# A change to a kernel

A Trainium2 kernel in Tile for eight cores. Each change is traced through the code before it is run; then its result is given, and at the end why.

## The inputs

From the reference program:

~~~python
D_MODEL = 2048
BATCH = 1
SEQ = 512
DEPTH = 2
MIX_WIDTH = 2048
CONV_WIDTH = 1024
CONV_KERNEL = 31
MOBA_HEADS = 8
MOBA_HEAD_DIM = 128
MOBA_WIDTH = MOBA_HEADS * MOBA_HEAD_DIM
MOBA_BLOCK = 256
MOBA_TOPK = 3
MOBA_QCHUNK = 32
EVEN_IN = 3 * CONV_WIDTH + 4 * MOBA_WIDTH
DSA_HEADS = 16
DSA_HEAD_DIM = 128
DSA_WIDTH = DSA_HEADS * DSA_HEAD_DIM
Q_LORA = 512
KV_LORA = 256
IDX_HEADS = 16
IDX_DIM = 64
DSA_TOPK_MAX = 256
DSA_QCHUNK = 128
ODD_IN = Q_LORA + KV_LORA + IDX_DIM + IDX_HEADS + DSA_WIDTH
N_EVEN = (DEPTH + 1) // 2
N_ODD = DEPTH // 2
EPS = 1e-6
kernel_name = 'hybrid_conformer_moba_dsa_block'
_drawn_inputs = setup_float32
def setup_float32(seed: int = 0) -> dict:
    key = jax.random.key(0)
    ks = jax.random.split(key, 24)
    f32 = jnp.float32
    out_mult = (2.0 * DEPTH) ** -0.5
    def w(k, shape, fan_in, mult=1.0):
        return jax.random.normal(k, shape, f32) * (mult * fan_in ** -0.5)
    def gain(k, shape):
        return 1.0 + 0.02 * jax.random.normal(k, shape, f32)
    def bias(k, shape):
        return 0.02 * jax.random.normal(k, shape, f32)
    return {
        'x': jax.random.normal(ks[0], (BATCH, SEQ, D_MODEL), f32),
        'even_norm': gain(ks[1], (N_EVEN, D_MODEL)),
        'even_w_in': w(ks[2], (N_EVEN, D_MODEL, EVEN_IN), D_MODEL),
        'even_b_glu': bias(ks[3], (N_EVEN, 2 * CONV_WIDTH)),
        'even_w_dw': w(ks[4], (N_EVEN, CONV_KERNEL, CONV_WIDTH), CONV_KERNEL),
        'even_b_dw': bias(ks[5], (N_EVEN, CONV_WIDTH)),
        'even_conv_ln_g': gain(ks[6], (N_EVEN, CONV_WIDTH)),
        'even_conv_ln_b': bias(ks[7], (N_EVEN, CONV_WIDTH)),
        'even_w_pw': w(ks[8], (N_EVEN, CONV_WIDTH, CONV_WIDTH), CONV_WIDTH),
        'even_b_pw': bias(ks[9], (N_EVEN, CONV_WIDTH)),
        'even_w_out': w(ks[10], (N_EVEN, MIX_WIDTH, D_MODEL), MIX_WIDTH, out_mult),
        'odd_norm': gain(ks[11], (N_ODD, D_MODEL)),
        'odd_w_in': w(ks[12], (N_ODD, D_MODEL, ODD_IN), D_MODEL),
        'odd_q_norm': gain(ks[13], (N_ODD, Q_LORA)),
        'odd_w_qb': w(ks[14], (N_ODD, Q_LORA, DSA_WIDTH), Q_LORA),
        'odd_kv_norm': gain(ks[15], (N_ODD, KV_LORA)),
        'odd_w_uk': w(ks[16], (N_ODD, DSA_HEADS, DSA_HEAD_DIM, KV_LORA), DSA_HEAD_DIM),
        'odd_w_uv': w(ks[17], (N_ODD, DSA_HEADS, KV_LORA, DSA_HEAD_DIM), KV_LORA),
        'odd_w_iq': w(ks[18], (N_ODD, Q_LORA, IDX_HEADS * IDX_DIM), Q_LORA),
        'odd_ik_ln_g': gain(ks[19], (N_ODD, IDX_DIM)),
        'odd_ik_ln_b': bias(ks[20], (N_ODD, IDX_DIM)),
        'odd_w_out': w(ks[21], (N_ODD, DSA_WIDTH, D_MODEL), DSA_WIDTH, out_mult),
        'final_norm': gain(ks[22], (D_MODEL,)),
    }
def setup_float32(seed=0):
    import zlib
    import numpy as np
    out = dict(_drawn_inputs(seed))
    spreads = {}
    factors = {'even_norm': 8.0,
     'even_b_glu': 8.0,
     'even_b_dw': 8.0,
     'even_conv_ln_g': 8.0,
     'even_conv_ln_b': 8.0,
     'even_b_pw': 8.0,
     'odd_norm': 6.607,
     'odd_q_norm': 8.0,
     'odd_kv_norm': 8.0,
     'odd_ik_ln_g': 8.0,
     'odd_ik_ln_b': 8.0,
     'final_norm': 2.824}
    for name, (base, spread) in spreads.items():
        noise = np.random.default_rng([zlib.crc32(name.encode()), seed]).standard_normal(out[name].shape)
        drawn = base * np.exp(spread * noise) if base else spread * noise
        out[name] = jnp.asarray(drawn.astype(out[name].dtype))
    for name, factor in factors.items():
        out[name] = (out[name] * factor).astype(out[name].dtype)
    return out
def setup_inputs():
    return {k: jnp.asarray(v).astype(jnp.bfloat16) for k, v in setup_float32(0).items()}
~~~

## The kernel

This version passes the check below. Parts that the changes do not touch are left out, as marked.

~~~python
from contextlib import ExitStack
from concourse import bass, mybir
from concourse.kernels.custom_comms.mesh import tile_mesh_alltoall_device
from concourse.libnrt import PhysicalAddress, logical_to_physical_core_id
from concourse.replica_groups import get_dma_mask_from_physical
F32 = mybir.dt.float32
BF = mybir.dt.bfloat16
F16 = mybir.dt.float16
I32 = mybir.dt.int32
AF = mybir.ActivationFunctionType
OP = mybir.AluOpType
AX = mybir.AxisListType
G8 = [list(range(8))]
T, D, P = 512, 2048, 128
EPS = 1e-6
NEG = -1.0e30
TOPK = 128
NI = 4
SC = 128.0 ** -0.5
def input_shard_spec():
    return {}
def kernel(tc, ins, outs):
    nc = tc.nc
    out = outs[0]
    x = ins["x"]
    w1 = ins["even_w_in"]
    w2 = ins["odd_w_in"]
    pid = nc.partition_id()
    ds = bass.ds
    def own(n, base=0):
        return ds(pid * n + base, n)
    with ExitStack() as st:
        sb = st.enter_context(tc.sbuf_pool(name="sb", bufs=1))
        wk = st.enter_context(tc.sbuf_pool(name="wk", bufs=2))
        ps = st.enter_context(tc.psum_pool(name="ps", bufs=4))
        pt = st.enter_context(tc.psum_pool(name="pt", bufs=2))
        st.enter_context(tc.manual_schedule(engines={mybir.EngineType.PE}))
        def acc():
            return ps.tile([P, 512], F32, name="acc", tag="acc")
        def small(shape, dt=F32):
            return pt.tile(shape, dt, name="sm", tag="sm")
        def tpb(shape, dt=BF):
            return pt.tile(shape, dt, name="tp", tag="tp")
        def tmp(tag, shape=None, dt=F32):
            return wk.tile(shape or [P, 512], dt, name="t" + tag, tag=tag)
        streams = iter(range(64))
        def allgather(d, s, pat):
            with tc.collective(replica_groups=G8, shared_outs=[d], sems=1, stream="x%d" % next(streams)) as cc:
                (sem,) = cc.sems
                inc = cc.remote_dma_broadcast_einops(d, s, remote_sem=sem, repeat=pat)
                cc.wait_inc(sem, inc, acquire=[d])
        def gather0(d, s):
            with tc.collective(replica_groups=G8, shared_outs=[d], sems=1, stream="x%d" % next(streams)) as cc:
                (sem,) = cc.sems
                for arm in tc.SwitchCoreId([mybir.EngineType.Pool], n=128):
                    rank = arm.logical % 8
                    phys = [logical_to_physical_core_id(arm.logical - rank + i, arm.node_id_4) for i in range(8)]
                    masks = [get_dma_mask_from_physical(p, phys[0]) for p in phys]
                    if rank == 0:
                        cc.wait_entry_barrier(synchronizes=[d])
                        cc.wait_inc(sem, sum(bin(m).count("1") for m in masks[1:]), acquire=[d])
                    else:
                        root = PhysicalAddress.from_phys(phys[0], node_id=arm.node_id_4)
                        cc.remote_dma(d[:, rank - 1, :], s, remote_sem=sem, pid=root.pnc, routing_id=root.rid,
                                      dma_engine_mask=masks[rank])
        def a2a(d, s):
            tile_mesh_alltoall_device(tc, d, s, replica_groups=G8, stream="x%d" % next(streams))
        wz = sb.tile([P, P], BF, name="wz")
        nc.vector.memset(wz[:], 0.0)
        wza = sb.tile([P, 1], F32, name="wza")
        nc.scalar.activation(wza[:], wz[:, 0:1], AF.Tanh)
        wzp = tpb([P, P], F32)
        for _ in range(27):
            nc.tensor.matmul(wzp[:], lhsT=wz[:], rhs=wz[:], start=True, stop=True)
        idf = sb.tile([P, P], F32, name="idf")
        nc.gpsimd.memset(idf[:], 0.0)
        nc.gpsimd.affine_select(out=idf[:], in_=idf[:], compare_op=OP.not_equal, fill=1.0, base=0,
                                pattern=[[-1, P]], channel_multiplier=1)
        idb = sb.tile([P, P], BF, name="idb")
        nc.vector.tensor_copy(idb[:], idf[:])
        vga = sb.tile([16, P], BF, name="vga")
        nc.sync.dma_start(out=vga[:], in_=ins["even_norm"][0, :].rearrange("(k p) -> k p", p=P))
        vec = sb.tile([P, P], BF, name="vec")
        nc.vector.memset(vec[:], 0.0)
        vcv = sb.tile([P, P], BF, name="vcv")
        nc.vector.memset(vcv[:], 0.0)
        xr = sb.tile([P, 4, 4, 512], BF, name="xr", tag="A")
        wa = sb.tile([P, 16, 2, P], BF, name="wa", tag="E")
        for c0, n in ((0, 256), (256, 256), (512, 512), (1024, 512), (1536, 512)):
            c = c0 // 512
            nc.sync.dma_start(out=xr[:, c, :, c0 % 512:c0 % 512 + n],
                              in_=x[0, :, c0:c0 + n].rearrange("(t p) f -> p t f", p=P))
            for j in range(2):
                nc.sync.dma_start(out=wa[:, c0 // P:(c0 + n) // P, j, :],
                                  in_=w1[0, c0:c0 + n, own(P, j * 1024)].rearrange("(k p) f -> p k f", p=P))
        GO, QN, KN, LG, LB, BP, IG, IB = 0, 16, 20, 22, 30, 38, 46, 47
        DW, B0, B1, BD = 0, 31, 32, 33
        def vrow(name, c0, n):
            nc.gpsimd.dma_start(out=vec[c0:c0 + n, :], in_=ins[name][0, :].rearrange("(k p) -> k p", p=P))
        nc.gpsimd.dma_start(out=vcv[B0:B0 + 1, :], in_=ins["even_b_glu"][0:1, own(P)])
        nc.gpsimd.dma_start(out=vcv[B1:B1 + 1, :], in_=ins["even_b_glu"][0:1, own(P, 1024)])
        nc.gpsimd.dma_start(out=vcv[DW:DW + 31, :], in_=ins["even_w_dw"][0, :, own(P)])
        nc.gpsimd.dma_start(out=vcv[BD:BD + 1, :], in_=ins["even_b_dw"][0:1, own(P)])
        vrow("even_conv_ln_g", LG, 8)
        vrow("even_conv_ln_b", LB, 8)
        vrow("even_b_pw", BP, 8)
        vrow("odd_norm", GO, 16)
        vrow("odd_q_norm", QN, 4)
        vrow("odd_kv_norm", KN, 2)
        nc.gpsimd.dma_start(out=vec[IG:IG + 1, 0:64], in_=ins["odd_ik_ln_g"][0:1, :])
        nc.gpsimd.dma_start(out=vec[IB:IB + 1, 0:64], in_=ins["odd_ik_ln_b"][0:1, :])
        wr = sb.tile([P, 5, 16, P], BF, name="wr", tag="B")
        for j, base in enumerate((5120, 4096, 3072, 6144, 2048)):
            nc.sync.dma_start(out=wr[:, j, :, :],
                              in_=w1[0, :, own(P, base)].rearrange("(k p) f -> p k f", p=P))
        xown = sb.tile([64, 2048], BF, name="xown", tag="XO")
        nc.sync.dma_start(out=xown[:], in_=x[0, own(64), :])
        wpw = sb.tile([P, 8, 1024], BF, name="wpw", tag="A")
        nc.sync.dma_start(out=wpw[:], in_=ins["even_w_pw"][0, :, :].rearrange("(k p) f -> p k f", p=P))
        wo = {}
        def wo_load(tag, k0, n, behind=None):
            w_ = sb.tile([P, n, 2048], BF, name="wo" + tag, tag=tag)
            if behind is not None:
                nc.gpsimd.tensor_copy(w_[0:1, 0, 0:1], behind)
            nc.sync.dma_start(out=w_[:], in_=ins["even_w_out"][0, k0 * P:(k0 + n) * P, :].rearrange("(k p) f -> p k f", p=P))
            for i in range(n):
                wo[k0 + i] = w_[:, i, :]
        wo_load("W0", 8, 4)
        wo_load("W1", 12, 4)
        idh = sb.tile([P, P], F16, name="idh")
        nc.vector.tensor_copy(idh[:], idf[:])
        nidb = sb.tile([P, P], BF, name="nidb")
        nc.vector.tensor_scalar(nidb[:], idf[:], NEG, None, OP.mult)
        onesf = sb.tile([P, P], F32, name="onesf")
        nc.vector.memset(onesf[:], 1.0)
        nhalf = sb.tile([P, 8], F32, name="nhalf")
        nc.vector.memset(nhalf[:], -0.5)
        cau = sb.tile([P, P], BF, name="cau")
        nc.gpsimd.memset(cau[:], 0.0)
        nc.gpsimd.affine_select(out=cau[:], in_=cau[:], compare_op=OP.is_ge, fill=1.0, base=0,
                                pattern=[[1, P]], channel_multiplier=-1)
        band = sb.tile([64, 960], F32, name="band", tag="PT")
        nc.gpsimd.memset(band[:], 0.0)
        nc.gpsimd.affine_select(out=band[:], in_=band[:], compare_op=OP.is_ge, fill=NEG, base=448,
                                pattern=[[-1, 960]], channel_multiplier=1)
        cb = sb.tile([P, 512], F32, name="cb")
        nc.gpsimd.memset(cb[64:128, :], 0.0)
        nc.gpsimd.tensor_copy(cb[0:64, :], band[:, ds(448 - pid * 64, 512)])
        steps = sb.tile([P, NI, 6], F32, name="steps")
        sgn = sb.tile([P, 5], F32, name="sgn")
        for i in range(NI):
            w = 5.0 ** -(i + 1)
            for h in range(2):
                hs = slice(64 * h, 64 * h + 64)
                nc.gpsimd.memset(steps[hs, i, 0:1], (1 + h) * w)
                nc.gpsimd.memset(steps[hs, i, 1:2], -(3 + h) * w)
            nc.gpsimd.memset(steps[:, i, 2:3], 0.0)
            nc.gpsimd.memset(steps[:, i, 3:4], w)
            nc.gpsimd.memset(steps[:, i, 4:5], -w)
            nc.gpsimd.memset(steps[:, i, 5:6], w * (1.0 - 2.0 ** -18))
        for i, v_ in enumerate((1.0, -1.0, 1.0, float(TOPK), float(2 * TOPK - T))):
            nc.gpsimd.memset(sgn[:, i:i + 1], v_)
        id2 = sb.tile([P, 64], F32, name="id2")
        nc.gpsimd.tensor_copy(id2[0:64, :], idf[0:64, 0:64])
        nc.gpsimd.tensor_copy(id2[64:128, :], idf[64:128, 64:128])
        iota8 = sb.tile([64, 8], F32, name="iota8")
        for i in range(8):
            nc.gpsimd.memset(iota8[:, i:i + 1], float(i))
        gap_ = tpb([P, 16])
        nc.tensor.transpose(gap_[:], vga[:], idb[0:16, 0:16])
        vg = sb.tile([P, 16], F32, name="vg")
        nc.vector.tensor_copy(vg[:], gap_[:])
        def bcast(v4, dst_ps, nt=4, np=P):
            for t in range(nt):
                nc.tensor.matmul(dst_ps[:, t * np:(t + 1) * np], lhsT=v4[:, t:t + 1].broadcast_to([np, P]),
                                 rhs=idf[0:np, 0:np], start=True, stop=True)
        def rsqrt(dst, src, n, np=P):
            nc.gpsimd.tensor_tensor(dst, src, nhalf[0:np, 0:n], OP.pow)
        def split(hi, lo, src):
            nc.scalar.copy(hi, src)
            nc.vector.tensor_tensor(lo, src, hi, OP.subtract)
        xh = sb.tile([P, 16, 512], BF, name="xh", tag="C")
        xl = sb.tile([P, 16, 512], BF, name="xl", tag="D")
        sq = sb.tile([P, 4, 4], F32, name="sq")
        one = sb.tile([P, 4], F32, name="one")
        sqat = (2, 4, 6, 9)
        av, ag = acc(), acc()
        tps = {}
        def x_t(k):
            tps[k] = tp = (tpb if k % 2 else small)([P, 512], BF)
            for t in range(4):
                nc.tensor.transpose(tp[:, t * P:(t + 1) * P], xr[:, k // 4, t, k % 4 * P:(k % 4 + 1) * P], idb[:])
        def x_m(k):
            tp = tps.pop(k)
            nc.scalar.activation(xh[:, k, :], tp[:], AF.Copy, scale=vg[:, k:k + 1])
            nc.vector.scalar_tensor_tensor(xl[:, k, :], tp[:], vg[:, k:k + 1], xh[:, k, :], OP.mult, OP.subtract)
            if k in sqat:
                b_ = sqat.index(k)
                nc.vector.tensor_tensor(one[:, b_:b_ + 1], xh[:, k, 0:1], xh[:, k, 0:1], OP.is_equal)
                for t in range(4):
                    junk = tmp("junk", [P, 512], BF)
                    if t % 2:
                        nc.scalar.activation(junk[:], xr[:, b_, t, :], AF.Square, scale=one[:, b_:b_ + 1],
                                             accum_out=sq[:, t, b_:b_ + 1])
                    else:
                        nc.vector.scalar_tensor_tensor(junk[:], xr[:, b_, t, :], one[:, b_:b_ + 1], xr[:, b_, t, :],
                                                       OP.mult, OP.mult, accum_out=sq[:, t, b_:b_ + 1])
            for j, a in enumerate((av, ag)):
                nc.tensor.matmul(a[:], lhsT=wa[:, k, j, :], rhs=xh[:, k, :], start=(k == 0), stop=False)
# ... lines 210 to 219 left out
        ms = sb.tile([P, 4], F32, name="ms")
        nc.vector.tensor_reduce(ms[:], sq[:], AX.X, OP.add)
        nc.vector.tensor_scalar(ms[:], ms[:], 1.0 / D, EPS, OP.mult, OP.add)
        rs1 = sb.tile([P, 4], F32, name="rs1")
        rsqrt(rs1[:], ms[:], 4)
        rsh = sb.tile([P, 2, 4], BF, name="rsh")
# ... lines 226 to 228 left out
        def proj(j, a=None, k0=0, k1=16):
            a = acc() if a is None else a
            for k in range(k0, k1):
                nc.tensor.matmul(a[:], lhsT=wr[:, j, k, :], rhs=xh[:, k, :], start=(k == 0), stop=False)
                nc.tensor.matmul(a[:], lhsT=wr[:, j, k, :], rhs=xl[:, k, :], start=False, stop=(k == 15))
            return a
# ... lines 235 to 240 left out
        r1 = sb.tile([P, 512], F32, name="r1", tag="R")
# ... lines 242 to 244 left out
        vc = sb.tile([P, P], F32, name="vc")
        nc.vector.tensor_copy(vc[:], vcp[:])
        def ccol(i):
            return vc[:, i:i + 1]
        hb1 = sb.tile([P, 1], F32, name="hb1")
        nc.vector.tensor_scalar(hb1[:], ccol(B1), 0.5, None, OP.mult)
        dwh = sb.tile([P, 31], F32, name="dwh")
        nc.vector.tensor_scalar(dwh[:], vc[:, DW:DW + 31], 0.5, None, OP.mult)
        u = sb.tile([P, 542], F32, name="u", tag="U")
# ... lines 254 to 263 left out
        vT = sb.tile([P, 512], F32, name="vT", tag="vT")
        nc.vector.tensor_tensor(vT[:], pv[:], r1[:], OP.mult)
        pk = proj(1)
        kT = sb.tile([P, 512], F32, name="kT", tag="kT")
        nc.vector.tensor_tensor(kT[:], pk[:], r1[:], OP.mult)
        y = sb.tile([P, 512], F32, name="y", tag="Y")
        yb_ = sb.tile([P, 512], F32, name="yb_", tag="gat")
# ... lines 271 to 279 left out
        yt = sb.tile([P, 8, 64], F32, name="yt", tag="yt")
# ... lines 281 to 284 left out
        wqb = sb.tile([P, 4, 256], BF, name="wqb")
        nc.sync.dma_start(out=wqb[:], in_=ins["odd_w_qb"][0, :, own(256)].rearrange("(k p) f -> p k f", p=P))
        wuk = sb.tile([P, 2, 256], BF, name="wuk")
        nc.sync.dma_start(out=wuk[:], in_=ins["odd_w_uk"][0, own(2), :, :].rearrange("h d c -> d h c"))
        wuv = sb.tile([P, 2, 2, P], BF, name="wuv")
        nc.sync.dma_start(out=wuv[:].rearrange("p h c d -> p (h c) d"),
                          in_=ins["odd_w_uv"][0, own(2), :, :].rearrange("h (c p) d -> p (h c) d", p=P))
        fnb = sb.tile([P, 256], BF, name="fnb")
        nc.sync.dma_start(out=fnb[:], in_=ins["final_norm"][own(256)].unsqueeze(0).broadcast_to([P, 256]))
        pq = proj(2)
        qT = sb.tile([P, 512], F32, name="qT", tag="qT")
# ... lines 296 to 299 left out
        vn = sb.tile([P, 4, P], F32, name="vn", tag="vn")
# ... lines 301 to 303 left out
        vt = sb.tile([P, P], F32, name="vt")
        nc.vector.tensor_copy(vt[:], vp[:])
        def col(i, n=P):
            return vt[0:n, i:i + 1]
        def vb(c0, n, w=64):
            return vt[:, c0:c0 + n].unsqueeze(2).broadcast_to([P, n, w])
        bph = sb.tile([P, 8], F32, name="bph")
        nc.vector.tensor_scalar(bph[:], vt[:, BP:BP + 8], 0.5, None, OP.mult)
        def gate2(a, r, dst):
            z = tmp("f32a")
            nc.vector.tensor_tensor(z[:], a[:], r, OP.mult)
            t_ = tmp("f32b")
            nc.scalar.activation(t_[:], z[:], AF.Tanh, scale=0.5)
            nc.vector.scalar_tensor_tensor(dst, t_[:], 1.0, z[:], OP.add, OP.mult)
        pbg = proj(3, None, 0, 2)
        pes = []
        for t in range(4):
            s = acc()
            w = (t + 1) * P
            nc.tensor.matmul(s[:, 0:w], lhsT=qT[:, t * P:(t + 1) * P], rhs=kT[:, 0:w], start=True, stop=False,
                             skip_group_check=True)
            nc.tensor.matmul(s[:, t * P:w], lhsT=cau[:], rhs=nidb[:], start=False, stop=True, skip_group_check=True)
            mx = wk.tile([P, 1], F32, name="mx", tag="mx")
            nc.vector.tensor_reduce(mx[:], s[:, 0:w], AX.X, OP.max, negate=True)
            pe = sb.tile([P, w], F32, name="pe%d" % t, tag=("pe0", "yas", "pe2", "ybr")[t])
            sm = wk.tile([P, 1], F32, name="smm", tag="smm")
            nc.scalar.activation(pe[:], s[:, 0:w], AF.Exp, bias=mx[:], accum_out=sm[:])
            nc.vector.reciprocal(sm[:], sm[:])
            nc.vector.tensor_scalar(pe[:], pe[:], sm[:], None, OP.mult)
            pes.append(pe)
        pbg = proj(3, pbg, 2, 11)
        with tc.high_priority(offset=150):
            yt2 = tmp("f32b", [P, 8, 64])
            nc.scalar.activation(yt2[:], yt[:], AF.Square)
            yr = sb.tile([P, 2, 64], F32, name="yr")
            for i, s_ in enumerate((yt, yt2)):
                nc.vector.tensor_reduce(yr[:, i, :], s_[:].rearrange("p r q -> p q r"), AX.X, OP.add)
            ys = small([64, 2])
            for i in range(2):
                nc.tensor.matmul(ys[:, i:i + 1], lhsT=yr[:, i, :], rhs=onesf[:, 0:1], start=True, stop=True)
            mu = sb.tile([64, 2], F32, name="mu")
            nc.vector.tensor_scalar(mu[:], ys[:], 1.0 / 1024, None, OP.mult)
            va = sb.tile([64, 2], F32, name="va")
# ... lines 347 to 349 left out
            cf1 = sb.tile([64, 2], F32, name="cf1")
# ... lines 351 to 353 left out
        with tc.high_priority(offset=150):
# ... lines 355 to 364 left out
            hh = sb.tile([P, 8, 2, 64], BF, name="hh", tag="hh")
            split(hh[:, :, 0, :], hh[:, :, 1, :], hf[:])
        PT = sb.tile([P, 4, 512], F32, name="PT", tag="PT")
        for t in range(4):
            tp = (small if t % 2 else tpb)([P, 4, P], F32)
            for kt in range(t + 1):
                nc.tensor.transpose(tp[:, kt, :], pes[t][:, kt * P:(kt + 1) * P], idf[:])
            nc.scalar.copy(PT[:, 0:t + 1, t * P:(t + 1) * P], tp[:, 0:t + 1, :])
        gb = sb.tile([P, 512], F32, name="gb", tag="g0")
        gate2(pbg, r1[:], gb[:])
        pag = proj(4)
        ga = sb.tile([P, 512], F32, name="ga", tag="g1")
        gate2(pag, r1[:], ga[:])
        gat = sb.tile([P, 8, 64], F32, name="gat", tag="gat")
        a2a(gat[:], ga[:].rearrange("p (s q) -> p s q", s=8))
        w2a = sb.tile([P, 8, 848], BF, name="w2a", tag="C")
        w2b = sb.tile([P, 8, 848], BF, name="w2b", tag="D")
        wlt = sb.tile([P, 10240], BF, name="wlt", tag="B")
# ... lines 383 to 397 left out
        ybs = sb.tile([P, 8, 2, 64], BF, name="ybs", tag="ybs")
        split(ybs[:, :, 0, :], ybs[:, :, 1, :], yf[:].rearrange("p (s q) -> p s q", s=8))
        ybr = sb.tile([P, 8, 2, 64], BF, name="ybr", tag="ybr")
# ... lines 401 to 410 left out
        yas = sb.tile([P, 8, 2, 64], BF, name="yas", tag="yas")
# ... lines 412 to 419 left out
        x2 = sb.tile([64, 2048], F32, name="x2", tag="PT")
        ssx = sb.tile([64, 4], F32, name="ssx")
        xx = sb.tile([64, 2, 8, 2, 256], BF, name="xx", tag="W0")
        xhs = sb.tile([P, 16, 64], BF, name="xhs", tag="yt")
        xall = sb.tile([P, 2, 8, 8, 64], BF, name="xall", tag="W1")
        def x2_m(c):
            for r in range(8):
                nc.tensor.matmul(xa[c][:], lhsT=yas[:, r, :, :].rearrange("p h q -> p (h q)"),
                                 rhs=wo[r][:, c * 512:(c + 1) * 512], start=False, stop=(r == 7))
        def x2_e(c):
            cs = slice(c * 512, (c + 1) * 512)
            lo_ = tmp("f32b", [64, 512])
            nc.scalar.copy(lo_[:], xa[c][64:128, :])
            nc.vector.tensor_tensor(x2[:, cs], xa[c][0:64, :], lo_[:], OP.add)
        xgs = {}
        def x2_t(c):
            xp = (small if c % 2 else tpb)([P, 4, 64], F32)
            for k in range(4):
                nc.tensor.transpose(xp[:, k, :], x2[:, (4 * c + k) * P:(4 * c + k + 1) * P], idf[0:64, 0:64])
            xgs[c] = xg = tmp("f32a", [P, 4, 64])
            nc.vector.tensor_tensor(xg[:], xp[:], vb(GO + 4 * c, 4), OP.mult)
        def x2_s(c):
            ks = slice(4 * c, 4 * c + 4)
            split(xo[:, ks, 0, :], xo[:, ks, 1, :], xgs[c][:])
            nc.scalar.copy(xhs[:, ks, :], xgs[c][:])
            if c % 2:
                g = c // 2
                allgather(xall[:, g, :, :, :].rearrange("p r k q -> p r (k q)"),
                          xhs[:, 8 * g:8 * g + 8, :].rearrange("p k q -> p (k q)"), "R p f -> S p R f")
        def x2_o(c):
            cs = slice(c * 512, (c + 1) * 512)
            junk = tmp("junk", [P, 512], BF)
            nc.scalar.activation(junk[0:64, :], x2[:, cs], AF.Square, accum_out=ssx[:, c:c + 1])
            xv = x2[:, cs].rearrange("q (s f) -> q s f", s=2)
            nc.gpsimd.tensor_copy(xx[:, 0, 2 * c:2 * c + 2, 0, :], xv)
            nc.gpsimd.tensor_tensor(xx[:, 0, 2 * c:2 * c + 2, 1, :], xv, xx[:, 0, 2 * c:2 * c + 2, 0, :], OP.subtract)
        z = sb.tile([64, 848], F32, name="z")
        zs = {}
        def z_m(c0, c1, k0, k1):
            if c0 not in zs:
                zs[c0] = acc()
            for k in range(k0, k1):
                w_ = (w2a if k < 8 else w2b)[:, k % 8, :]
                nc.tensor.matmul(zs[c0][:, 0:c1 - c0], lhsT=xo[:, k, :, :].rearrange("p h q -> p (h q)"), rhs=w_[:, c0:c1],
                                 start=(k == 0), stop=(k == 15))
        def z_e(c0, c1):
            zl = tmp("f32b", [64, 512])
            nc.scalar.copy(zl[:, 0:c1 - c0], zs[c0][64:128, 0:c1 - c0])
            nc.vector.tensor_tensor(z[:, c0:c1], zs[c0][0:64, 0:c1 - c0], zl[:, 0:c1 - c0], OP.add)
        gps = [acc(), None]
        def gate_mm(h, k0, k1):
            if gps[h] is None:
                gps[h] = acc()
            for k in range(k0, k1):
                nc.tensor.matmul(gps[h][:], lhsT=w2g[:, k, h * P:(h + 1) * P], rhs=xall[:, k // 8, :, k % 8, :],
                                 start=(k == 0), stop=(k == 15))
        AD = {mybir.EngineType.DVE, mybir.EngineType.Activation}
        with tc.manual_schedule(engines=AD), tc.high_priority(offset=400):
# ... lines 478 to 500 left out
            tsv = sb.tile([64, 5], F32, name="tsv")
            nc.vector.tensor_reduce(tsv[:, 4:5], ssx[:], AX.X, OP.add)
            vv = sb.tile([64, 4], F32, name="vv")
            nc.vector.tensor_scalar(vv[:, 3:4], tsv[:, 4:5], 1.0 / D, EPS, OP.mult, OP.add)
            ex = sb.tile([64, 1], F32, name="ex")
# ... lines 506 to 509 left out
            jk = tmp("junk", [P, 512], BF)
            nc.scalar.activation(jk[0:64, 0:64], z[:, 768:832], AF.Square, accum_out=tsv[:, 2:3])
            nc.scalar.activation(jk[0:64, 64:320], z[:, 512:768], AF.Square, accum_out=tsv[:, 1:2])
            nc.vector.tensor_reduce(tsv[:, 3:4], z[:, 768:832], AX.X, OP.add)
            ikm = sb.tile([64, 2], F32, name="ikm")
            nc.vector.tensor_scalar(ikm[:, 0:1], tsv[:, 3:4], 1.0 / 64, None, OP.mult)
# ... lines 516 to 519 left out
            iwv = sb.tile([P, 8], F32, name="iwv")
# ... lines 521 to 523 left out
            tc4 = sb.tile([64, 4], F32, name="tc4")
# ... lines 525 to 527 left out
            iwa = sb.tile([P, 8], F32, name="iwa")
            nc.scalar.activation(iwa[:], iwv[:], AF.Abs)
            iws = sb.tile([P, 8], F32, name="iws")
            nc.scalar.activation(iws[:], iwv[:], AF.Sign)
            zn = sb.tile([64, 256], F32, name="zn", tag="XO")
            nc.gpsimd.tensor_scalar(zn[:], z[:, 512:768], tc4[:, 1:2], None, OP.mult)
            ikn = sb.tile([64, 64], F32, name="ikn")
# ... lines 535 to 538 left out
            cqs = sb.tile([P, 2, 4, 64], BF, name="cqs", tag="hh")
# ... lines 540 to 542 left out
            ikf = sb.tile([64, 64], F32, name="ikf")
            nc.vector.tensor_scalar(ikf[:], ikp[:], col(IG, 64), col(IB, 64), OP.mult, OP.add)
            iks = sb.tile([P, 2, 64], BF, name="iks")
# ... lines 546 to 548 left out
            cqg = sb.tile([P, 4, 64], F32, name="cqg", tag="gat")
            nc.vector.tensor_tensor(cqg[:], cqp[:], vb(QN, 4), OP.mult)
            nc.vector.tensor_tensor(iks[0:64, 1, :], ikf[:], iks[0:64, 0, :], OP.subtract)
            ika = sb.tile([P, 8, 2, 64], BF, name="ika", tag="kT")
# ... lines 553 to 555 left out
        iq2 = sb.tile([P, 8, 2, 64], BF, name="iq2", tag="vT")
        iqps = {}
        def iq_m(g, l):
            if l == 0:
                iqps[g] = small([P, 4, 64])
            for m in range(4):
                for k in range(4):
                    nc.tensor.matmul(iqps[g][:, m, :], lhsT=wiq[:, k, (4 * g + m) * P:(4 * g + m + 1) * P],
                                     rhs=cqs[:, l, k, :], start=(m == 0 and k == 0 and l == 0),
                                     stop=(k == 3 and l == 1), skip_group_check=True)
        def iq_e(g):
            ms_ = slice(4 * g, 4 * g + 4)
            srcs = [iqps[g][h * 64:(h + 1) * 64, :, :] for h in range(2)]
            for h in range(2):
                nc.scalar.copy(iq2[0:64, ms_, h, :], srcs[h])
            for h in range(2):
                nc.vector.tensor_tensor(iq2[64:128, ms_, h, :], srcs[h], iq2[0:64, ms_, h, :], OP.subtract)
        st.enter_context(tc.manual_schedule(engines=AD))
        with tc.high_priority(offset=400):
# ... lines 575 to 583 left out
            jk = tmp("junk", [P, 512], BF)
            nc.scalar.activation(jk[0:64, :], z[:, 0:512], AF.Square, accum_out=tsv[:, 0:1])
            nc.vector.scalar_tensor_tensor(vv[:, 0:1], tsv[:, 0:1], 1.0 / 512, ex[:], OP.mult, OP.add)
            rsqrt(tc4[:, 0:1], vv[:, 0:1], 1, 64)
            latk = sb.tile([P, 2, 64], F16, name="latk")
            for k in range(2):
                nc.scalar.activation(latk[:, k, :], lnp[:, k, :], AF.Copy, scale=col(KN + k))
            latka = sb.tile([P, 8, 2, 64], F16, name="latka", tag="g1")
            allgather(latka[:].rearrange("p r k q -> p r (k q)"), latk[:].rearrange("p k q -> p (k q)"), "R p f -> S p R f")
            lata = sb.tile([P, 8, 4, 64], F16, name="lata", tag="PT")
            r2a = sb.tile([P, 8, 64], F32, name="r2a", tag="R")
            rbs = sb.tile([P, 2, 64], F32, name="rbs")
            r2o = sb.tile([P, 64], F32, name="r2o")
            lat = sb.tile([P, 4, 64], F16, name="lat")
            def lat_m():
                rb = tpb([P, 2, 64], F32)
                for i, c in enumerate((0, 3)):
                    bcast(tc4[:, c:c + 1], rb[:, i, :], 1, 64)
                nc.scalar.copy(rbs[:], rb[:])
                nc.gpsimd.tensor_tensor(lat[:], cqg[:], rbs[:, 0:1, :].broadcast_to([P, 4, 64]), OP.mult)
                allgather(lata[:].rearrange("p r k q -> p r (k q)"), lat[:].rearrange("p k q -> p (k q)"), "R p f -> S p R f")
                nc.gpsimd.tensor_copy(r2o[:], rbs[:, 1, :])
                allgather(r2a[:], r2o[:], "R p f -> S p R f")
            sacc = sb.tile([P, 512], F32, name="sacc", tag="Y")
            rl4 = sb.tile([P, 4, 512], F32, name="rl4", tag="W2")
            for m in range(8):
# ... lines 610 to 616 left out
                if m == 0:
                    nc.vector.scalar_tensor_tensor(sacc[:], rl, iws[:, 0:1], cb[:], OP.mult, OP.add)
                else:
                    nc.vector.scalar_tensor_tensor(sacc[:], rl, iws[:, m:m + 1], sacc[:], OP.mult, OP.add)
                if m == 3:
                    lat_m()
            gts = []
            for h in range(2):
                gts.append(sb.tile([P, 512], F32, name="go%d" % h, tag="g%d" % h))
            zgs = []
            def gate_z(h):
                zg = tmp("f32b")
                zgs.append(zg)
                nc.vector.tensor_tensor(zg[:], gps[h][:], r2a[:].rearrange("p r q -> p (r q)"), OP.mult)
                nc.scalar.activation(gts[h][:], zg[:], AF.Tanh, scale=0.5)
            def gate_g(h):
                nc.vector.scalar_tensor_tensor(gts[h][:], gts[h][:], 1.0, zgs[h][:], OP.add, OP.mult)
            dsa = sb.tile([P, 7168], F16, name="dsa", tag="D")
# ... lines 635 to 637 left out
            kvn = sb.tile([P, 4, 256], F16, name="kvn", tag="yt")
            qd = sb.tile([P, 2, 512], F16, name="qd", tag="yas")
# ... lines 640 to 648 left out
            def q_a(h):
                a = acc()
                for k in range(4):
                    nc.tensor.matmul(a[:], lhsT=wqb[:, k, h * P:(h + 1) * P], rhs=lata[:, :, k, :], start=(k == 0), stop=(k == 3))
                qas.append(a)
            def q_d(h):
                nc.scalar.mul(qd[:, h, :], qas[h][:], SC)
            def q_b(h):
                for c in range(2):
                    qbs[h, c] = b = acc()
                    nc.tensor.matmul(b[:], lhsT=wuk[:, h, c * P:(c + 1) * P], rhs=qd[:, h, :], start=True, stop=True)
            def q_l(h, c):
                nc.scalar.copy(ql[:, h, c, :], qbs[h, c][:])
# ... lines 662 to 671 left out
            sc2 = sb.tile([P, 512], F32, name="sc", tag="qT")
# ... lines 673 to 675 left out
            gm = sb.tile([P, P], F32, name="gm")
            nc.vector.tensor_reduce(gm[:], sc2[:].rearrange("q (c p) -> q p c", c=4), AX.X, OP.max)
            lo = sb.tile([P, 1], F32, name="lo")
            nc.vector.tensor_reduce(lo[:], gm[:], AX.X, OP.min)
            m8 = sb.tile([P, 8], F32, name="m8")
            nc.vector.max(out=m8[:], in_=gm[:])
            nc.vector.tensor_scalar(lo[:], lo[:], -1.0e29, None, OP.max)
            rg = sb.tile([P, 1], F32, name="rg")
            nc.vector.tensor_tensor(rg[:], m8[:, 7:8], lo[:], OP.subtract)
            stp = sb.tile([P, NI, 6], F32, name="stp")
            nc.vector.tensor_scalar(stp[:], steps[:], rg[:], None, OP.mult)
            late = sb.tile([1, 4], F32, name="late")
            def hold(g, src):
                nc.vector.tensor_tensor(late[:, g:g + 1], src, src, OP.is_equal)
                x_ = xall[0:1, g // 2, 0, 4 * (g % 2), 0:1]
                nc.gpsimd.tensor_tensor(x_, x_, late[:, g:g + 1], OP.mult)
            cj = sb.tile([P, 512], BF, name="cj", tag="ybs")
            cnt = sb.tile([P, NI, 2], F32, name="cnt")
            ge = sb.tile([P, NI, 4], F32, name="ge")
            nn = sb.tile([P, NI], F32, name="nn")
            bs = sb.tile([P, NI + 1, 3], F32, name="bs")
            pre = sb.tile([P, NI, 3], F32, name="pre")
            nc.vector.scalar_tensor_tensor(bs[:, 0, :], sgn[:, 0:3], lo[:], stp[:, 0, 0:3], OP.mult, OP.add)
            for i in range(NI):
                jk = tmp("junk", [P, 512], BF)
                nc.scalar.activation(jk[:], sc2[:], AF.Sign, bias=bs[:, i, 1:2], accum_out=cnt[:, i, 1:2])
                nc.vector.tensor_scalar(cj[:], sc2[:], bs[:, i, 0:1], None, OP.is_ge, OP.add, accum_out=cnt[:, i, 0:1])
                if i < NI - 1:
                    nc.vector.scalar_tensor_tensor(pre[:, i, :], sgn[:, 0:3], bs[:, i, 2:3], stp[:, i + 1, 0:3], OP.mult, OP.add)
                nc.vector.scalar_tensor_tensor(ge[:, i, 0:2], cnt[:, i, :], 1.0, sgn[:, 3:5], OP.mult, OP.is_ge,
                                               accum_out=ge[:, i, 2:3])
                for o_, i_ in ((0, 64), (64, 0)):
                    nc.vector.tensor_tensor(nn[o_:o_ + 64, i:i + 1], ge[o_:o_ + 64, i, 2:3], ge[i_:i_ + 64, i, 2:3], OP.add)
                if i < NI - 1:
                    nc.vector.scalar_tensor_tensor(bs[:, i + 1, :], stp[:, i, 3:6], nn[:, i:i + 1], pre[:, i, :], OP.mult, OP.add)
                else:
                    nc.vector.scalar_tensor_tensor(bs[:, i + 1, 2:3], stp[:, i, 5:6], nn[:, i:i + 1], bs[:, i, 2:3], OP.mult, OP.add)
                if i < 2:
                    q_l(1, i)
                if i > 0:
                    hold(i - 1, nn[0:1, i:i + 1])
            lof = bs[0:64, NI, 2:3]
            nlt = sb.tile([64, 1], F32, name="nlt")
            nc.vector.tensor_scalar(cj[0:64, :], sc, lof, None, OP.is_lt, OP.add, accum_out=nlt[:])
            hold(3, nlt[0:1, :])
            wn = sb.tile([64, 512], F32, name="wn", tag="U")
            nc.vector.scalar_tensor_tensor(wn[:], cj[0:64, :], -1.0e32, sc, OP.mult, OP.subtract)
            pos = sb.tile([64, 1], F32, name="pos")
            nc.vector.tensor_scalar(pos[:], nlt[:], -1.0, float(T - TOPK), OP.mult, OP.add)
            nc.vector.tensor_scalar(pos[:], pos[:], 0.0, 7.0, OP.max, OP.min)
            nc.vector.max(out=m8[0:64, :], in_=wn[:])
            oh = sb.tile([64, 8], F32, name="oh")
            nthr = sb.tile([64, 1], F32, name="nthr")
            nc.vector.scalar_tensor_tensor(oh[:], iota8[:], pos[:], m8[0:64, :], OP.is_equal, OP.mult, accum_out=nthr[:])
            ns = sb.tile([64, 512], F16, name="ns", tag="ybr")
            for g in range(2):
                gs = slice(256 * g, 256 * g + 256)
                nc.vector.tensor_scalar(ns[:, gs], sc[:, gs], -1.0, nthr[:], OP.mult, OP.is_gt)
                allgather(nsa[:, g, :, :], ns[:, gs], "R p f -> S p R f")
        gate_mm(1, 0, 16)
        a2a(xx[:, 1, :, :, :].rearrange("p s h f -> p s (h f)"), xx[:, 0, :, :, :].rearrange("p s h f -> p s (h f)"))
        wo2 = sb.tile([P, 16, 256], BF, name="wo2", tag="A")
        nc.sync.dma_start(out=wo2[:], in_=ins["odd_w_out"][0, :, own(256)].rearrange("(k p) f -> p k f", p=P))
        og = sb.tile([P, 4, 2, P], BF, name="og", tag="yas")
        oall = sb.tile([P, 4, 8, 2, P], BF, name="oall", tag="W2")
        PT2 = sb.tile([P, 2, 4, 512], F16, name="PT2", tag="W3")
        pea = sb.tile([P, 2, 4, 512], F16, name="pea", tag="B")
        dga = sb.tile([P, 2, 4, P], F16, name="dga", tag="U")
        nmx = sb.tile([P, 8], F32, name="nmx")
        sms = sb.tile([P, 8], F32, name="sms")
        ss, tts, avs, ols = {}, {}, {}, {}
        def ht(i):
            return i // 2 % 2, 2 * (i // 4) + i % 2
        def at_q(i):
            h, t = ht(i)
            ss[i] = s = acc()
            w = (t + 1) * P
            for c in range(2):
                nc.tensor.matmul(s[:, 0:w], lhsT=ql[:, h, c, t * P:(t + 1) * P], rhs=kvT[:, c, 0:w],
                                 start=(c == 0), stop=False, skip_group_check=True)
        def at_w(i, n):
            for _ in range(n):
                nc.tensor.matmul(ss[i][:], lhsT=wz[:], rhs=kvT[:, 0, :], start=False, stop=True, skip_group_check=True)
        def at_m(i):
            h, t = ht(i)
            w = (t + 1) * P
            for b in range(2):
                for g in range((w + 255) // 256):
                    k1 = min(w, 256 * g + 256)
                    nc.tensor.matmul(ss[i][64 * b:64 * b + 64, 256 * g:k1], lhsT=nidb[0:64, 0:64],
                                     rhs=nsa[:, g, 2 * t + b, 0:k1 - 256 * g],
                                     start=False, stop=(b == 1), skip_group_check=True)
        def at_s(i):
            at_q(i)
            at_m(i)
        def at_x(i):
            h, t = ht(i)
            w = (t + 1) * P
            nc.vector.tensor_reduce(nmx[:, i:i + 1], ss[i][:, 0:w], AX.X, OP.max, negate=True)
            nc.scalar.activation(pea[:, h, t, 0:w], ss[i][:, 0:w], AF.Exp, bias=nmx[:, i:i + 1], accum_out=sms[:, i:i + 1])
        def at_r(i):
            h, t = ht(i)
            nc.vector.reciprocal(sms[:, i:i + 1], sms[:, i:i + 1])
            nc.vector.tensor_scalar(dga[:, h, t, :], idb[:], sms[:, i:i + 1], None, OP.mult)
        def at_t(i):
            h, t = ht(i)
            tts[i] = tp = (small if i % 2 else tpb)([P, 4, P], F32)
            for kt in range(t + 1):
                nc.tensor.matmul(tp[:, kt, :], lhsT=pea[:, h, t, kt * P:(kt + 1) * P], rhs=dga[:, h, t, :],
                                 start=True, stop=True)
        def at_c(i, eng):
            h, t = ht(i)
            eng(PT2[:, h, 0:t + 1, t * P:(t + 1) * P], tts[i][:, 0:t + 1, :])
        def at_v(hf, h):
            q1 = hf * 256
            avs[hf, h] = a = small([P, 512]) if (hf, h) == (1, 0) else acc()
            for c in range(2):
                for kt in range(2 * hf + 2):
                    q0 = max(kt * P - q1, 0)
                    nc.tensor.matmul(a[:, c * 256 + q0:c * 256 + 256], lhsT=kvn[:, kt, c * P:(c + 1) * P],
                                     rhs=PT2[:, h, kt, q1 + q0:q1 + 256], start=(kt == 0), stop=(kt == 2 * hf + 1),
                                     skip_group_check=True)
        def at_l(hf, h):
            ols[hf, h] = ol = wk.tile([P, 2, 256], BF, name="ol", tag="ol")
            nc.scalar.copy(ol[:].rearrange("p c q -> p (c q)"), avs[hf, h][:])
        def at_o(hf, h):
            b = small([P, 256])
            for c in range(2):
                nc.tensor.matmul(b[:], lhsT=wuv[:, h, c, :], rhs=ols[hf, h][:, c, :], start=(c == 0), stop=(c == 1))
            nc.vector.scalar_tensor_tensor(og[:, 2 * hf:2 * hf + 2, h, :], b[:].rearrange("p (t q) -> p t q", t=2), 0.5,
                                           gts[h][:, hf * 256:hf * 256 + 256].rearrange("p (t q) -> p t q", t=2),
                                           OP.mult, OP.mult)
            if h == 1:
                for t in (2 * hf, 2 * hf + 1):
                    allgather(oall[:, t, :, :, :].rearrange("p r h q -> p r (h q)"),
                              og[:, t, :, :].rearrange("p h q -> p (h q)"), "R p f -> S p R f")
        fall = sb.tile([P, 4, 8, 130], I32, name="fall", tag="C")
        nc.gpsimd.memset(fall[:], 0)
        ot = [sb.tile([P, 2, 2048], BF, name="ot%d" % i, tag=("E", "D")[i]) for i in range(2)]
        fs = sb.tile([P, 4, 2], F32, name="fs")
        aas = {}
        def f_cols(t):
            return ((0, 128), (128, 256)) if t == 3 else ((0, 256),)
        def f_res(t):
            for i, (c0, c1) in enumerate(f_cols(t)):
                aas[t, i] = aa = tpb([P, 512], F32) if t == 3 else acc()
                for b in range(2):
                    for l in range(2):
                        nc.tensor.matmul(aa[64 * b:64 * b + 64, 0:c1 - c0], lhsT=idb[0:64, 0:64],
                                         rhs=xx[:, 1, 2 * t + b, l, c0:c1], start=(l == 0), stop=False, skip_group_check=True)
        def f_mm(t, r0=0, r1=8):
            for i, (c0, c1) in enumerate(f_cols(t)):
                for r in range(r0, r1):
                    for h in range(2):
                        nc.tensor.matmul(aas[t, i][:, 0:c1 - c0], lhsT=oall[:, t, r, h, :], rhs=wo2[:, 2 * r + h, c0:c1],
                                         start=False, stop=(h == 1 and r == 7), skip_group_check=True)
        def f_sq(t, i=0):
            c0, c1 = f_cols(t)[i]
            junk = tmp("junk", [P, 512], BF)
            nc.scalar.activation(junk[:, 0:c1 - c0], aas[t, i][:, 0:c1 - c0], AF.Square,
                                 accum_out=fall[:, t, 0, 128 + i:129 + i].bitcast(F32))
        def f_fin(t, i=0):
            c0, c1 = f_cols(t)[i]
            nc.vector.tensor_tensor(fall[:, t, 0, c0 // 2:c1 // 2].bitcast(BF), aas[t, i][:, 0:c1 - c0], fnb[:, c0:c1], OP.mult)
            if c1 == 256:
                gather0(fall[:, t, 1:8, :], fall[:, t, 0, :])
        def f_e1(t):
            fa = fall[:, t, :, :]
            nc.vector.tensor_reduce(fs[:, t, 0:1], fa[:, :, 128:130].bitcast(F32), AX.XY, OP.add)
            nc.vector.tensor_scalar(fs[:, t, 0:1], fs[:, t, 0:1], 1.0 / D, EPS, OP.mult, OP.add)
            rsqrt(fs[:, t, 1:2], fs[:, t, 0:1], 1)
        def f_e2(t, eng, r0, r1):
            fa = fall[:, t, r0:r1, 0:128].bitcast(BF)
            o_ = ot[t // 2][:, t % 2, r0 * 256:r1 * 256].rearrange("p (r f) -> p r f", r=r1 - r0)
            if eng is nc.scalar:
                nc.scalar.activation(o_, fa, AF.Copy, scale=fs[:, t, 1:2])
            else:
                nc.vector.tensor_scalar(o_, fa, fs[:, t, 1:2], None, OP.mult)
        def f_st(t, r0, r1):
            nc.sync.dma_start(out=out[0, t * P:(t + 1) * P, r0 * 256:r1 * 256], in_=ot[t // 2][:, t % 2, r0 * 256:r1 * 256])
        cpv, cpa = nc.vector.tensor_copy, nc.scalar.copy
        gate_z(0)
        gate_z(1)
        at_q(0)
        at_q(1)
        at_q(2)
        at_w(2, 3)
        at_m(0)
        at_x(0)
        at_m(1)
        at_x(1)
        at_q(3)
        at_m(2)
        at_r(0)
        at_x(2)
        at_m(3)
        at_w(3, 2)
        at_r(1)
        at_t(0)
        at_x(3)
        at_s(4)
        at_t(1)
        at_w(4, 1)
        at_c(0, cpv)
        at_c(1, cpa)
        at_r(2)
        at_t(2)
        at_r(3)
        at_q(5)
        at_t(3)
        at_m(5)
        at_w(5, 1)
        at_c(2, cpv)
        at_c(3, cpa)
        at_x(4)
        gate_g(0)
        at_v(0, 0)
        at_v(0, 1)
        at_l(0, 0)
        at_l(0, 1)
        at_x(5)
        gate_g(1)
        at_q(6)
        at_r(4)
        at_o(0, 0)
        at_o(0, 1)
        at_m(6)
        at_t(4)
        at_x(6)
        at_q(7)
        at_m(7)
        at_r(5)
        at_t(5)
        f_res(0)
        f_res(1)
        at_c(4, cpv)
        at_x(7)
        at_c(5, cpa)
        at_r(6)
        f_res(2)
        at_t(6)
        f_res(3)
        at_r(7)
        at_t(7)
        at_v(1, 0)
        at_c(6, cpv)
        at_c(7, cpa)
        at_l(1, 0)
        at_v(1, 1)
        at_o(1, 0)
        at_l(1, 1)
        f_mm(0, 0, 2)
        at_o(1, 1)
        f_mm(0, 2, 8)
        f_sq(0)
        f_fin(0)
        f_mm(1)
        f_sq(1)
        f_fin(1)
        f_mm(2)
        f_sq(2)
        f_e1(0)
        f_fin(2)
        f_e1(1)
        f_e2(0, nc.vector, 0, 8)
        f_mm(3)
        f_sq(3, 0)
        f_fin(3, 0)
        f_sq(3, 1)
        f_fin(3, 1)
        with tc.If(pid == 0):
            f_st(0, 0, 8)
            f_e2(1, nc.vector, 0, 6)
            f_e2(1, nc.scalar, 6, 8)
            f_st(1, 0, 8)
            f_e1(2)
            f_e2(2, nc.vector, 0, 6)
            f_e2(2, nc.scalar, 6, 8)
            f_st(2, 0, 8)
            f_e1(3)
            f_e2(3, nc.vector, 0, 4)
            f_e2(3, nc.scalar, 6, 8)
            f_st(3, 0, 4)
            f_e2(3, nc.vector, 4, 6)
            f_st(3, 4, 8)
~~~

## The check

Each version is built for the chip and then run in the instruction-level simulator with its race detector on. The run must end, and the outputs must be finite and agree with the reference within bounds. A version can fail by a data race, a semaphore race, a deadlock, NaN or inf, wrong values, a read of memory that it has not written, or a refusal by the build. The simulator fills memory that was never written with NaN and refuses most reads of bytes that still belong to an earlier tile. Tile gives a tile its slot at its first write; tiles of one tag take their slots in the order in which the code first writes them, while other ready work may be reordered; a deadlock over slots is found when the kernel is built. The race detector takes semaphore waits and drains, with what follows from them, as order. Queue order serves between TensorE's matmuls and transposes, except in the row-tile case below; on another engine it does not order a compute instruction's write after an earlier compute instruction's read, whatever the distance. It also counts as data races, when nothing orders them, two engines on one PSUM bank and 32-partition quadrant, reads included; two matmuls from different row tiles of one tiling mode into one bank and quadrant; and two Pool instructions in which different Q7 cores both read or both write the same 16 partitions, the cores being counted from each operand's start partition. A wait on an engine's compute instruction covers its earlier compute instructions. Most reads of SBUF or PSUM bytes last written under another tensor's name are refused, padding included.

## Change 1, to the kernel above

~~~diff
--- before.py
+++ after.py
@@ -56,13 +56,11 @@
                     rank = arm.logical % 8
                     phys = [logical_to_physical_core_id(arm.logical - rank + i, arm.node_id_4) for i in range(8)]
                     masks = [get_dma_mask_from_physical(p, phys[0]) for p in phys]
+                    root = PhysicalAddress.from_phys(phys[0], node_id=arm.node_id_4)
+                    cc.remote_dma(d[:, rank, :], s, remote_sem=sem, pid=root.pnc, routing_id=root.rid,
+                                  dma_engine_mask=masks[rank])
                     if rank == 0:
-                        cc.wait_entry_barrier(synchronizes=[d])
-                        cc.wait_inc(sem, sum(bin(m).count("1") for m in masks[1:]), acquire=[d])
-                    else:
-                        root = PhysicalAddress.from_phys(phys[0], node_id=arm.node_id_4)
-                        cc.remote_dma(d[:, rank - 1, :], s, remote_sem=sem, pid=root.pnc, routing_id=root.rid,
-                                      dma_engine_mask=masks[rank])
+                        cc.wait_inc(sem, sum(bin(m).count("1") for m in masks), acquire=[d])
         def a2a(d, s):
             tile_mesh_alltoall_device(tc, d, s, replica_groups=G8, stream="x%d" % next(streams))
         wz = sb.tile([P, P], BF, name="wz")
@@ -809,6 +807,7 @@
                 for t in (2 * hf, 2 * hf + 1):
                     allgather(oall[:, t, :, :, :].rearrange("p r h q -> p r (h q)"),
                               og[:, t, :, :].rearrange("p h q -> p (h q)"), "R p f -> S p R f")
+        fin = sb.tile([P, 4, 130], I32, name="fin", tag="kT")
         fall = sb.tile([P, 4, 8, 130], I32, name="fall", tag="C")
         nc.gpsimd.memset(fall[:], 0)
         ot = [sb.tile([P, 2, 2048], BF, name="ot%d" % i, tag=("E", "D")[i]) for i in range(2)]
@@ -833,15 +832,16 @@
             c0, c1 = f_cols(t)[i]
             junk = tmp("junk", [P, 512], BF)
             nc.scalar.activation(junk[:, 0:c1 - c0], aas[t, i][:, 0:c1 - c0], AF.Square,
-                                 accum_out=fall[:, t, 0, 128 + i:129 + i].bitcast(F32))
+                                 accum_out=fin[:, t, 128 + i:129 + i].bitcast(F32))
         def f_fin(t, i=0):
             c0, c1 = f_cols(t)[i]
-            nc.vector.tensor_tensor(fall[:, t, 0, c0 // 2:c1 // 2].bitcast(BF), aas[t, i][:, 0:c1 - c0], fnb[:, c0:c1], OP.mult)
+            nc.vector.tensor_tensor(fin[:, t, c0 // 2:c1 // 2].bitcast(BF), aas[t, i][:, 0:c1 - c0], fnb[:, c0:c1], OP.mult)
             if c1 == 256:
-                gather0(fall[:, t, 1:8, :], fall[:, t, 0, :])
+                w = 128 + len(f_cols(t))
+                gather0(fall[:, t, :, 0:w], fin[:, t, 0:w])
         def f_e1(t):
             fa = fall[:, t, :, :]
-            nc.vector.tensor_reduce(fs[:, t, 0:1], fa[:, :, 128:130].bitcast(F32), AX.XY, OP.add)
+            nc.vector.tensor_reduce(fs[:, t, 0:1], fa[:, :, 128:128 + len(f_cols(t))].bitcast(F32), AX.XY, OP.add)
             nc.vector.tensor_scalar(fs[:, t, 0:1], fs[:, t, 0:1], 1.0 / D, EPS, OP.mult, OP.add)
             rsqrt(fs[:, t, 1:2], fs[:, t, 0:1], 1)
         def f_e2(t, eng, r0, r1):
~~~

### Trace

1. The diff, hunk by hunk.
 - `gather0`: every rank, 0 included, issues `cc.remote_dma(d[:, rank, :], s, ...)` to the root. Rank 0 loses `cc.wait_entry_barrier(synchronizes=[d])`, and its `wait_inc` threshold sums all eight masks instead of `masks[1:]`.
 - New SBUF tile `fin`, `[P, 4, 130]` I32, tag "kT".
 - `f_sq`: the accumulator output goes to `fin[:, t, 128 + i]` instead of `fall[:, t, 0, 128 + i]`.
 - `f_fin`: the product goes to `fin[:, t, c0 // 2:c1 // 2]`. The call becomes `gather0(fall[:, t, :, 0:w], fin[:, t, 0:w])` with `w = 128 + len(f_cols(t))`.
 - `f_e1`: the reduction reads columns `128:128 + len(f_cols(t))` instead of `128:130`.
 PSUM banks and the number of collectives are unchanged.

2. Destination indices. Before, `d = fall[:, t, 1:8, :]` had seven rows and rank r used index r-1, so rank 1 landed in row 1 and rank 7 in row 7. Now `d = fall[:, t, :, 0:w]` has eight rows and rank r uses index r: rank 0 row 0, rank 3 row 3, rank 7 row 7. The last index is in bounds, and every core's 256 columns land in the row that `f_e2` maps to `r * 256`. Source and destination have the same shape: `[128, 129]` for t = 0, 1, 2 and `[128, 130]` for t = 3. No transfer repeats an element or steps partitions outside dim 0.

3. Is every byte of the source written under the name `fin` before it is sent?
 For t = 0, `f_cols` gives `((0, 256),)`. `f_sq(0)` writes column 128 and `f_fin(0)` writes 0:128 through the bf16 bitcast. With w = 129 the send reads 0:129, all written. t = 1 and 2 have the same shape.
 For t = 3 the pairs are (0,128) and (128,256). `f_sq(3, 0)` writes column 128, `f_fin(3, 0)` writes 0:64 and sends nothing since c1 = 128. `f_sq(3, 1)` writes column 129, `f_fin(3, 1)` writes 64:128 and sends 0:130.
 Column 129 of `fin` for t < 3 is never written; it is outside w, so it is never read. There is no memset of `fin`, and none is needed.

4. Is every byte that the root reads written? `nc.gpsimd.memset(fall[:], 0)` still covers all of `fall` on each core. On the root, `f_e1(0)` reads column 128 of eight rows: eight partial sums, each delivered by its core. For t = 3 it reads 128:130, sixteen partial sums. Before, column 129 for t < 3 held zero and added nothing, so the sums agree. `AX.XY` over `[P, 8, 1]` still collapses to `[P, 1]`.

5. The other seven cores run `f_e1(0)`, `f_e1(1)` and `f_e2(0, nc.vector, 0, 8)` too, since these stand before `tc.If(pid == 0)`. Their `fall` used to hold their own values in row 0 and now holds only memset zeros. The sum is 0, then `EPS` is added: 1e-6 to the power -0.5 is 1000, and 0 times 1000 is 0. This is finite and is stored by no core but core 0. No NaN arises.

6. Does removing `wait_entry_barrier` let a remote write arrive before the root's memset? The wait stood only in the rank 0 arm, the one arm that issued no DMA. The seven senders never called it, yet they are the ones whose writes had to be held until the root's `d` was ready; that protection therefore belongs to the collective and its `remote_dma`. `allgather` has the form that rank 0 takes now: a remote send, then `cc.wait_inc(sem, inc, acquire=[d])`, with no explicit barrier call on any core. Rank 0 now has a send of its own to carry its entry wait. The inner builder code is not printed; the printed uses support this reading.

7. Is the semaphore count right? Before, seven sends gave the sum of popcounts of `masks[1:]`. Rank r sends with `masks[r]`, so each contributes popcount(`masks[r]`). Rank 0 now adds popcount(`masks[0]`), and the threshold is the sum over all eight: the total of all increments. No proper subset reaches it, so the wait cannot be met with one sender missing. The Trainium skill's page on DMA says that only the full count means that all data landed, and here the full count is awaited. The four gathers are separate collectives opened one after another, each with its own `sem` from `cc.sems`, so increments of t = 1 do not enter the wait of t = 0. `masks[0]` was already computed in the passing code, so its call does not newly raise. Whether a mask to oneself could be empty is not printed; an empty one would add 0 to the threshold.

8. Can the self-send be illegal? Source and destination are SBUF and the issuer is Pool; `PhysicalAddress.from_phys(phys[0], ...)` is now also evaluated in the rank 0 arm, with the value the others use. Source `fin` and destination `fall` are different tiles, so no overlap. The Pool arm is the same engine in `SwitchCoreId`. A send to the own core is also part of the all-gather pattern `"R p f -> S p R f"`, whose outputs such as `oall` are read for all eight r. This remains the least certain construct.

9. Ordering on core 0. ACT writes `fin[:, t, 128]`, DVE writes 0:128, and the gather names `fin[:, t, 0:w]` as its source, so the dependency tracking covers both before the send. `f_sq(1)` writes another t, so it does not touch bytes in flight; each byte of `fin` is written at most once, and no write follows the send's read. After the gather, `acquire=[d]` covers all eight rows including row 0, so `f_e1` and `f_e2` wait for the self-copy as well.

10. Tag "kT": `kT`, then `ika`, then `fin`, in code order, one slot. `kT` is `[P, 512]` F32, 2048 bytes; `ika` is 8·2·64·2 = 2048 bytes; `fin` is 4·130·4 = 2080 bytes, a growth of 32 per partition. `ika` is a gather output for the index scores; its readers, presumably in the left-out lines 610 to 616 of the `m` loop, come well before `f_sq(0)`, whose operands need the selection `nsa` and the attention. `kT`'s printed readers are the `qT` matmuls. So `fin`'s first write waits on finished work and no slot cycle forms. Other cores' writes into `ika` end before its local acquire, so none can land in `fin`.

11. Could the new dependence of rank 0 on its own `fin` block Pool for ever? For t = 0 the root needs `f_fin(0)`, hence `f_mm(0)`, hence `oall[:, 0]`, whose gather precedes in the trace. Each peer's send for t needs its own `f_fin(t)` and the entry barrier; none needs the root's gathered result. `rsqrt` on Pool for `f_e1(0)` comes after the wait it depends on. No cycle appears.

12. Operand legality: the ACT accumulator output is fp32 at a 4-byte column; the DVE write is bf16 in SBUF, one PSUM input plus `fnb`. The DMA reads 516-byte or 520-byte runs in SBUF.

13. Weighing. Indices, written bytes, counts, slot reuse and ordering all close. The riskiest new access is rank 0's self-send into `fall[:, t, 0, 0:w]` without the explicit entry wait; it is closed by `cc.wait_inc(sem, sum(bin(m).count("1") for m in masks), acquire=[d])` together with the barrier that every sender already relied on. The residual doubt is the builder's treatment of a self-addressed `remote_dma`. The forecast is a pass.

Verdict before the run: it passes the check (chance of passing: 80 in 100).

### Result

The version passed the check.

## Why change 1 passed

A near version read memory that it had not written, or went out of bounds:

~~~text
concourse.bass_interp.WorkerFailure: Worker process crashed during simulation: 2 (exit code 1), 3 (exit code 1), 4 (exit code 1), 5 (exit code 1), 6 (exit code 1), 7 (exit code 1), 8 (exit code 1)
Worker 2 raised RuntimeError: Attempt to read data for sbuf tensor fall_1660 (id: 208) accessed memory that's potentially conflicting with
- w2a_905 (line 378, id: 116)
(The other workers' errors are in this exception's `raised`, and on stderr.)
~~~

From that version to this one:

~~~diff
--- before.py
+++ after.py
@@ -810,4 +810,5 @@
         fin = sb.tile([P, 4, 130], I32, name="fin", tag="kT")
         fall = sb.tile([P, 4, 8, 130], I32, name="fall", tag="C")
+        nc.gpsimd.memset(fall[:], 0)
         ot = [sb.tile([P, 2, 2048], BF, name="ot%d" % i, tag=("E", "D")[i]) for i in range(2)]
         fs = sb.tile([P, 4, 2], F32, name="fs")
~~~

The place where this could most easily have broken is `fall` on the seven cores that are not the root. Every core runs `f_e1(0)`, `f_e1(1)` and `f_e2(0, nc.vector, 0, 8)` ahead of `tc.If(pid == 0)`, and these read all eight rows of `fall[:, t, :, :]`. After the change `f_sq` and `f_fin` write `fin`, and `gather0` delivers only to the root, so on the other cores no printed line but `nc.gpsimd.memset(fall[:], 0)` writes `fall`. `fall` shares tag "C" with `w2a`.

The near version lacks exactly that memset. Workers 2 to 8 crashed and the first is not listed, which likely is the root, whose rows were filled by the sends. Worker 2's message names the pair: a read of `fall` over bytes of `w2a`. The rule comes from the message and the check: most reads of bytes last written under another tensor's name are refused. The reading instruction is not named; likely it is the reduction in `f_e1(0)`.

On the root, `sum(bin(m).count("1") for m in masks)` equals the increments of all eight senders, and `acquire=[d]` makes later reads of the gathered rows wait for that count, the self-sent row included.

On a chip. No chip run of this version is shown, and a pass in the simulator leaves that open.

The trace in hindsight. The forecast was right. Steps 4 and 5 decided it: the kept memset covers `fall`, and non-root cores read its zeros, finite and never stored. Step 13 ranks the self-send as riskiest, whereas the near version's crash shows the memset to be the line that mattered. Step 5's "holds only memset zeros" holds for the seven cores. Steps 7 and 10 recount correctly: eight masks; 2048, 2048 and 2080 bytes. Step 11's "after the wait it depends on" is loose: `wait_inc` itself holds no engine here; later accesses of `d` wait for the count. Step 6 rested on a guess about the collective's inner entry barrier, step 10 partly on left-out readers. The pass settles, for the simulator, the self-send and the removed `wait_entry_barrier`.

To carry over. When a result is moved to a separate send buffer and gathered to one core only, check on every other core who still writes the destination before code outside the root's branch reads it.
